# A change to a kernel

A Trainium2 kernel in Tile. Each change is traced through the code before it is run; then its result is given, and at the end why.

## The reference

~~~python
import numpy as np
def setup_inputs():
    return {
        "x": np.random.randn(8192, 8192).astype(np.float32),
    }
def reference(x: np.ndarray) -> np.ndarray:
    return np.std(x, axis=1)
import numpy as _np_drawn
_drawn = setup_inputs
def setup_inputs():
    _np_drawn.random.seed(6380020)
    return _drawn()
~~~

## The kernel

This version passes the check below.

~~~python
from contextlib import ExitStack
import concourse.bass as bass
import concourse.tile as tile
from concourse import bass_utils, mybir
from concourse._compat import with_exitstack
FP32 = mybir.dt.float32
ACTF = mybir.ActivationFunctionType
ALU = mybir.AluOpType
@with_exitstack
def kernel_body(
    ctx: ExitStack,
    tc: tile.TileContext,
    x: bass.AP,
    out: bass.AP,
):
    ctx.enter_context(tc.tile_critical(sync_engine=mybir.EngineType.Pool))
    nc = tc.nc
    P = nc.NUM_PARTITIONS
    R, C = x.shape
    N = float(C)
    F = nc.vector.BN_STATS_FMAX
    SD = nc.vector.BN_STATS_DIM
    AX = mybir.AxisListType.X
    TR = 4
    E = 16
    G = (R // P - TR) // 2
    GA = (R // P - E) // 2
    B0 = 2 * (G - 1)
    T0 = 2 * GA * P
    xg = x[0:T0, :].rearrange("(g p j) m -> g p (j m)", g=GA, p=P, j=2)
    xe = x[T0:R, :].rearrange("(p e) m -> p (e m)", p=P)
    xg = [xg[g] for g in range(GA)] + [xe[:, 2 * k * C:2 * (k + 1) * C] for k in range(G - GA)]
    xt_rows = [xe[:, (E - TR + t) * C:(E - TR + t + 1) * C] for t in range(TR)]
    out_g = out[0:T0].rearrange("(g q) -> g q", q=2 * P)
    out_e = out[T0:R].rearrange("(p e) -> p e", p=P)
    ACT_ROW = 3072
    N_D = float(C - ACT_ROW)
    H = C // 2
    pieces = [(3072, 768), (1536, 1024), (1024, 0), (1024, 512), (512, 0), (512, 0), (256, 0), (256, 0)]
    def sb(name, shape, dt=FP32):
        return ctx.enter_context(nc.sbuf_tensor(name, shape, dt))[:]
    def sem(name):
        return ctx.enter_context(nc.semaphore(name))
    NBUF = 3
    buf = [sb(f"x{i}", [P, 2 * C]) for i in range(NBUF)]
    dump = sb("dump", [P, C], mybir.dt.uint8)
    s_all = sb("s_all", [P, 2 * G + TR])
    q_all = sb("q_all", [P, 2 * G + TR])
    half = sb("half", [P, 2])
    agg = sb("agg", [P, 2 * G + TR - 1 - B0, 2])
    ident = sb("ident", [P, P])
    cinv = sb("cinv", [P, 1])
    nd = sb("nd", [P, 1])
    vN = sb("vN", [P, 2 * G])
    m2 = sb("m2", [P, 2 * G])
    u, w, uq, wq = (sb(n, [P, TR]) for n in ("u", "w", "uq", "wq"))
    t3 = sb("t3", [P, TR - 1])
    warm = sb("warm", [P, 1])
    fin = sb("fin", [P, 2])
    std_e = sb("std_e", [P, E])
    std_g = sb("std_g", [GA, P, 2])
    n_act = sum(1 for _, a in pieces if a)
    n_bn = sum(-(-(n - a) // F) for n, a in pieces)
    tri = sb("tri", [P, 3 * n_act + n_bn * SD])
    q_p = sb("q_p", [P, n_act])
    m_p = sb("m_p", [P, n_act])
    bns = [sb(f"bn{i}", [P, (C - ACT_ROW) // F * SD]) for i in range(2)]
    ps_g = ctx.enter_context(nc.psum_tensor("ps_g", [GA, 2, P], FP32))[:]
    class Line:
        def __init__(self, eng, name):
            self.eng, self.sem, self.n = eng, sem(name), 0
        def did(self, ins):
            ins.then_inc(self.sem, 1)
            self.n += 1
            return self.n
        def need(self, line, n):
            self.eng.wait_ge(line.sem, n)
    V = Line(nc.vector, "v")
    A = Line(nc.scalar, "a")
    Q = Line(nc.gpsimd, "q")
    T = Line(nc.tensor, "t")
    free, token, row_done, squared = sem("free"), sem("token"), sem("row_done"), sem("squared")
    lane = [sem(f"lane{i}") for i in range(NBUF)]
    NT = 4 + len(pieces)
    tail = [sem(f"tail{i}") for i in range(NT)]
    done_g, done_e = sem("done_g"), sem("done_e")
    def landed(g):
        return lane[g % NBUF], 16 * (g // NBUF + 1)
    xl, xa, xb = (buf[k % NBUF] for k in (G - 1, G, G + 1))
    for eng in (nc.vector, nc.scalar):
        eng.addr_align(128, offset=0, max_nops=0)
    def load(dst, src, s):
        nc.sync.dma_start(out=dst, in_=src).then_inc(s, 16)
    for g in range(G):
        if g >= NBUF:
            nc.sync.wait_ge(free, g - NBUF + 1)
        load(buf[g % NBUF], xg[g], lane[g % NBUF])
    nc.sync.wait_ge(free, G - NBUF + 1)
    for i, t in enumerate((0, 1)):
        load(xa[:, i * C:(i + 1) * C], xt_rows[t], tail[i])
    nc.sync.wait_ge(free, G - NBUF + 2)
    for h in range(2):
        load(xb[:, h * H:(h + 1) * H], xt_rows[2][:, h * H:(h + 1) * H], tail[2 + h])
    c0 = 0
    for i, (n, _) in enumerate(pieces):
        load(xb[:, C + c0:C + c0 + n], xt_rows[3][:, c0:c0 + n], tail[4 + i])
        c0 += n
    def q_op(op, *args, **kw):
        Q.need(Q, Q.n)
        return Q.did(op(*args, **kw))
    q_warm = Q.did(nc.gpsimd.memset(warm, 1.0))
    Q.did(nc.gpsimd.memset(ident, 1.0))
    q_ident = q_op(nc.gpsimd.affine_select, out=ident, in_=ident, compare_op=ALU.is_equal,
                   fill=0.0, base=0, pattern=[[-1, P]], channel_multiplier=1)
    Q.did(nc.gpsimd.memset(cinv, 1.0 / N))
    Q.did(nc.gpsimd.memset(nd, N_D))
    for j, a in enumerate(a for _, a in pieces if a):
        Q.did(nc.gpsimd.memset(tri[:, 3 * j:3 * j + 1], float(a)))
    v_group = []
    for g in range(G - 1):
        nc.vector.wait_ge(*landed(g))
        v_group.append(V.did(nc.vector.reduce_sum(
            out=s_all[:, 2 * g:2 * g + 2],
            in_=buf[g % NBUF].rearrange("p (j m) -> p j m", j=2), axis=AX)))
    def squash(src, n, func, acc, scale=1.0):
        A.need(A, A.n)
        return nc.scalar.activation(out=dump[:, 0:n], in_=src, func=func, scale=scale, accum_out=acc)
    LOOPS = (G - 1) // NBUF
    A.need(Q, q_warm)
    A.did(nc.scalar.activation(out=warm, in_=warm, func=ACTF.Sqrt))
    with nc.scalar.Fori(0, LOOPS * 2 * NBUF, 2 * NBUF) as col:
        for b in range(NBUF):
            nc.scalar.wait_ge(token, 1)
            nc.scalar.nop().then_inc(token, -1)
            for j in range(2):
                squash(buf[b][:, j * C:(j + 1) * C], C, ACTF.Square,
                       q_all[:, bass.ds(col + (2 * b + j), 1)]).then_inc(row_done, 1)
                nc.scalar.wait_ge(row_done, 1)
                nc.scalar.nop().then_inc(row_done, -1)
            nc.scalar.nop().then_inc(squared, 1)
    a_group = {}
    for g in range(LOOPS * NBUF, G - 1):
        nc.scalar.wait_ge(*landed(g))
        for j in range(2):
            a_group[g] = A.did(squash(buf[g % NBUF][:, j * C:(j + 1) * C], C, ACTF.Square,
                                      q_all[:, 2 * g + j:2 * g + j + 1]))
    a_groups = A.n
    for g in range(G - 1):
        if g < LOOPS * NBUF:
            nc.tensor.wait_ge(*landed(g))
            nc.tensor.nop().then_inc(token, 1)
        T.need(V, v_group[g])
        if g in a_group:
            T.need(A, a_group[g])
        else:
            nc.tensor.wait_ge(squared, g + 1)
        nc.tensor.nop().then_inc(free, 1)
    def bn_cols(bn, k, src):
        n = src.shape[1]
        for d0 in range(0, n, F):
            V.did(nc.vector.bn_stats(out=bn[:, k * SD:(k + 1) * SD], in_=src[:, d0:min(n, d0 + F)]))
            k += 1
        return k
    def aggregated(out_ap, bn):
        V.need(V, V.n)
        return V.did(nc.vector.bn_aggr(out=out_ap, in_=bn))
    def shared(r, parts):
        bn = bns[r % 2]
        k = 0
        for i, (src, arrived) in enumerate(parts):
            a = ACT_ROW // len(parts)
            qa, sa = (q_all[:, r:r + 1], s_all[:, r:r + 1]) if i == 0 else (half[:, 1:2], half[:, 0:1])
            nc.scalar.wait_ge(*arrived)
            A.did(squash(src[:, 0:a], a, ACTF.Square, qa))
            A.did(squash(src[:, 0:a], a, ACTF.Copy, sa))
            nc.vector.wait_ge(*arrived)
            k = bn_cols(bn, k, src[:, a:src.shape[1]])
        aggregated(agg[:, r - B0, :], bn)
    def joined(out_ap, r0, r1):
        n = r1 - r0
        ndb = nd.to_broadcast((P, n))
        cb = cinv.to_broadcast((P, n))
        dm, dv = agg[:, r0 - B0:r1 - B0, 0], agg[:, r0 - B0:r1 - B0, 1]
        u_, w_ = uq[:, 0:n], wq[:, 0:n]
        q_op(nc.gpsimd.tensor_mul, u_, dm, dm)
        q_op(nc.gpsimd.tensor_add, u_, u_, dv)
        q_op(nc.gpsimd.tensor_mul, u_, u_, ndb)
        q_op(nc.gpsimd.tensor_add, u_, u_, q_all[:, r0:r1])
        q_op(nc.gpsimd.tensor_mul, w_, dm, ndb)
        q_op(nc.gpsimd.tensor_add, w_, w_, s_all[:, r0:r1])
        q_op(nc.gpsimd.tensor_mul, w_, w_, w_)
        q_op(nc.gpsimd.tensor_mul, w_, w_, cb)
        return q_op(nc.gpsimd.tensor_sub, out_ap, u_, w_)
    def v_op(op, *args, **kw):
        V.need(V, V.n)
        return V.did(op(*args, **kw))
    last = landed(G - 1)
    V.need(A, a_groups)
    v_op(nc.vector.scalar_tensor_tensor, out=m2[:, 0:B0], in0=s_all[:, 0:B0], scalar=1.0 / N,
         in1=s_all[:, 0:B0], op0=ALU.mult, op1=ALU.mult)
    v_op(nc.vector.tensor_sub, vN[:, 0:B0], q_all[:, 0:B0], m2[:, 0:B0])
    shared(B0, [(xl[:, 0:C], last)])
    shared(B0 + 1, [(xl[:, C:2 * C], last)])
    a_pair = A.n
    shared(2 * G, [(xa[:, 0:C], (tail[0], 16))])
    V.need(A, a_pair)
    dm, dv = agg[:, 0:2, 0], agg[:, 0:2, 1]
    u_, w_ = u[:, 0:2], w[:, 0:2]
    v_op(nc.vector.tensor_mul, u_, dm, dm)
    v_op(nc.vector.tensor_add, u_, u_, dv)
    v_op(nc.vector.scalar_tensor_tensor, out=u_, in0=u_, scalar=N_D, in1=q_all[:, B0:2 * G],
         op0=ALU.mult, op1=ALU.add)
    V.did(nc.vector.scalar_tensor_tensor(out=w_, in0=dm, scalar=N_D, in1=s_all[:, B0:2 * G],
                                         op0=ALU.mult, op1=ALU.add))
    v_op(nc.vector.scalar_tensor_tensor, out=w_, in0=w_, scalar=1.0 / N, in1=w_,
         op0=ALU.mult, op1=ALU.mult)
    v_groups = v_op(nc.vector.tensor_sub, vN[:, B0:2 * G], u_, w_)
    vg = vN[:, 0:2 * GA].rearrange("p (g j) -> p g j", j=2)
    T.need(V, v_groups)
    T.need(Q, q_ident)
    for j in range(2):
        T.did(nc.tensor.transpose(ps_g[:, j, :], vg[:, :, j], ident))
    shared(2 * G + 1, [(xa[:, C:2 * C], (tail[1], 16))])
    A.need(T, T.n)
    for j in range(2):
        a_std = A.did(nc.scalar.activation(out=std_g[:, :, j], in_=ps_g[:, j, :], func=ACTF.Sqrt,
                                           scale=1.0 / N))
    A.did(nc.scalar.activation(out=std_e[:, 0:E - TR], in_=vN[:, 2 * GA:2 * G], func=ACTF.Sqrt,
                               scale=1.0 / N))
    nc.sync.wait_ge(A.sem, a_std)
    nc.sync.dma_start(out=out_g, in_=std_g.rearrange("g p j -> g (p j)")).then_inc(done_g, 16)
    r = 2 * G + 2
    shared(r, [(xb[:, 0:H], (tail[2], 16)), (xb[:, H:C], (tail[3], 16))])
    v_blocks, a_blocks = V.n, A.n
    c0, k, j = C, 0, 0
    for i, (n, a) in enumerate(pieces):
        src = xb[:, c0:c0 + n]
        if a:
            cnt, mean, m2v = (tri[:, 3 * j + e:3 * j + e + 1] for e in range(3))
            nc.scalar.wait_ge(tail[4 + i], 16)
            A.did(squash(src[:, 0:a], a, ACTF.Copy, mean, scale=1.0 / a))
            A.did(squash(src[:, 0:a], a, ACTF.Square, q_p[:, j:j + 1]))
            if j == 0:
                Q.need(V, v_blocks)
                Q.need(A, a_blocks)
                q_op(nc.gpsimd.tensor_add, s_all[:, r:r + 1], s_all[:, r:r + 1], half[:, 0:1])
                q_op(nc.gpsimd.tensor_add, q_all[:, r:r + 1], q_all[:, r:r + 1], half[:, 1:2])
                q_t3 = joined(t3, 2 * G, r + 1)
            Q.need(A, A.n)
            q_op(nc.gpsimd.tensor_mul, m_p[:, j:j + 1], mean, mean)
            q_op(nc.gpsimd.tensor_mul, m_p[:, j:j + 1], m_p[:, j:j + 1], cnt)
            q_op(nc.gpsimd.tensor_sub, m2v, q_p[:, j:j + 1], m_p[:, j:j + 1])
            j += 1
        nc.vector.wait_ge(tail[4 + i], 16)
        k = bn_cols(tri[:, 3 * n_act:], k, src[:, a:n])
        c0 += n
    A.need(Q, q_t3)
    A.did(nc.scalar.activation(out=std_e[:, E - TR:E - 1], in_=t3, func=ACTF.Sqrt, scale=1.0 / N))
    V.need(Q, Q.n)
    v_fin = aggregated(fin, tri)
    A.need(V, v_fin)
    A.did(nc.scalar.activation(out=std_e[:, E - 1:E], in_=fin[:, 1:2], func=ACTF.Sqrt))
    nc.sync.wait_ge(A.sem, A.n)
    nc.sync.dma_start(out=out_e, in_=std_e).then_inc(done_e, 16)
    nc.sync.wait_ge(done_g, 16)
    nc.sync.wait_ge(done_e, 16)
_INS = ['x']
_OUTS = [((8192,), 'float32')]
def kernel(**inputs):
    import numpy as _np
    import concourse.bacc as _bacc
    import concourse.tile as _tile
    from concourse import mybir as _mybir
    from concourse.bass_utils import run_bass_kernel_spmd as _run
    nc = _bacc.Bacc("TRN2", target_bir_lowering=False, num_devices=1)
    arrays, args = {}, []
    for name in _INS:
        a = _np.ascontiguousarray(inputs[name])
        if a.dtype.kind in "iu":
            a = a.astype(_np.int64)
        arrays[f"in_{name}_dram"] = a
        args.append(nc.dram_tensor(f"in_{name}_dram", a.shape, _mybir.dt.from_np(a.dtype), kind="ExternalInput").ap())
    for i, (shape, dtype) in enumerate(_OUTS):
        dt = _mybir.dt.from_np(_np.dtype(dtype))
        args.append(nc.dram_tensor(f"out_{i}_dram", shape, dt, kind="ExternalOutput").ap())
    with _tile.TileContext(nc) as tc:
        kernel_body(tc, *args)
    r = _run(nc, [arrays], core_ids=[0])
    got = tuple(r.results[0][f"out_{i}_dram"] for i in range(len(_OUTS)))
    return got[0]
~~~

## The check

Each version is built for the chip and then run in the instruction-level simulator with its race detector on. The run must end, and the outputs must be finite and agree with the reference within bounds. A version can fail by a data race, a semaphore race, a deadlock, NaN or inf, wrong values, a read of memory that it has not written, or a refusal by the build. The simulator fills memory that was never written with NaN and refuses most reads of bytes that still belong to an earlier tile. Tile gives a tile its slot at its first write; tiles of one tag take their slots in the order in which the code first writes them, while other ready work may be reordered; a deadlock over slots is found when the kernel is built. The race detector takes semaphore waits and drains, with what follows from them, as order. Queue order serves between TensorE's matmuls and transposes, except in the row-tile case below; on another engine it does not order a compute instruction's write after an earlier compute instruction's read, whatever the distance. It also counts as data races, when nothing orders them, two engines on one PSUM bank and 32-partition quadrant, reads included; two matmuls from different row tiles of one tiling mode into one bank and quadrant; and two Pool instructions in which different Q7 cores both read or both write the same 16 partitions, the cores being counted from each operand's start partition. A wait on an engine's compute instruction covers its earlier compute instructions. Most reads of SBUF or PSUM bytes last written under another tensor's name are refused, padding included.

## Change 1, to the kernel above

~~~diff
--- before.py
+++ after.py
@@ -13,8 +13,9 @@
     x: bass.AP,
     out: bass.AP,
 ):
+    nc = tc.nc
+    nc.vector.addr_align(128, offset=0, max_nops=0)
     ctx.enter_context(tc.tile_critical(sync_engine=mybir.EngineType.Pool))
-    nc = tc.nc
     P = nc.NUM_PARTITIONS
     R, C = x.shape
     N = float(C)
@@ -34,9 +35,8 @@
     out_g = out[0:T0].rearrange("(g q) -> g q", q=2 * P)
     out_e = out[T0:R].rearrange("(p e) -> p e", p=P)
     ACT_ROW = 3072
-    N_D = float(C - ACT_ROW)
     H = C // 2
-    pieces = [(3072, 768), (1536, 1024), (1024, 0), (1024, 512), (512, 0), (512, 0), (256, 0), (256, 0)]
+    pieces = [(3072, 1024), (2048, 1024), (1024, 0), (1024, 512), (512, 0), (256, 0), (256, 0)]
     def sb(name, shape, dt=FP32):
         return ctx.enter_context(nc.sbuf_tensor(name, shape, dt))[:]
     def sem(name):
@@ -44,27 +44,19 @@
     NBUF = 3
     buf = [sb(f"x{i}", [P, 2 * C]) for i in range(NBUF)]
     dump = sb("dump", [P, C], mybir.dt.uint8)
-    s_all = sb("s_all", [P, 2 * G + TR])
-    q_all = sb("q_all", [P, 2 * G + TR])
-    half = sb("half", [P, 2])
-    agg = sb("agg", [P, 2 * G + TR - 1 - B0, 2])
+    s_all, q_all, m2g, vN = (sb(n, [P, 2 * G]) for n in ("s_all", "q_all", "m2g", "vN"))
+    agg = sb("agg", [P, TR + 1, 2])
+    fin = sb("fin", [P, 2])
     ident = sb("ident", [P, P])
-    cinv = sb("cinv", [P, 1])
-    nd = sb("nd", [P, 1])
-    vN = sb("vN", [P, 2 * G])
-    m2 = sb("m2", [P, 2 * G])
-    u, w, uq, wq = (sb(n, [P, TR]) for n in ("u", "w", "uq", "wq"))
-    t3 = sb("t3", [P, TR - 1])
     warm = sb("warm", [P, 1])
-    fin = sb("fin", [P, 2])
     std_e = sb("std_e", [P, E])
     std_g = sb("std_g", [GA, P, 2])
-    n_act = sum(1 for _, a in pieces if a)
-    n_bn = sum(-(-(n - a) // F) for n, a in pieces)
-    tri = sb("tri", [P, 3 * n_act + n_bn * SD])
-    q_p = sb("q_p", [P, n_act])
-    m_p = sb("m_p", [P, n_act])
-    bns = [sb(f"bn{i}", [P, (C - ACT_ROW) // F * SD]) for i in range(2)]
+    counts = [a for _, a in pieces if a]
+    def triples(name, cols, n):
+        return sb(name, [P, 3 * n + sum(-(-c // F) for c in cols) * SD])
+    tris = [triples(f"tri{i}", [C - ACT_ROW], 1) for i in range(TR)]
+    tri_h = triples("tri_h", [H - ACT_ROW // 2] * 2, 2)
+    tri = triples("tri", [n - a for n, a in pieces], len(counts))
     ps_g = ctx.enter_context(nc.psum_tensor("ps_g", [GA, 2, P], FP32))[:]
     class Line:
         def __init__(self, eng, name):
@@ -87,8 +79,6 @@
     def landed(g):
         return lane[g % NBUF], 16 * (g // NBUF + 1)
     xl, xa, xb = (buf[k % NBUF] for k in (G - 1, G, G + 1))
-    for eng in (nc.vector, nc.scalar):
-        eng.addr_align(128, offset=0, max_nops=0)
     def load(dst, src, s):
         nc.sync.dma_start(out=dst, in_=src).then_inc(s, 16)
     for g in range(G):
@@ -105,26 +95,25 @@
     for i, (n, _) in enumerate(pieces):
         load(xb[:, C + c0:C + c0 + n], xt_rows[3][:, c0:c0 + n], tail[4 + i])
         c0 += n
-    def q_op(op, *args, **kw):
-        Q.need(Q, Q.n)
-        return Q.did(op(*args, **kw))
     q_warm = Q.did(nc.gpsimd.memset(warm, 1.0))
     Q.did(nc.gpsimd.memset(ident, 1.0))
-    q_ident = q_op(nc.gpsimd.affine_select, out=ident, in_=ident, compare_op=ALU.is_equal,
-                   fill=0.0, base=0, pattern=[[-1, P]], channel_multiplier=1)
-    Q.did(nc.gpsimd.memset(cinv, 1.0 / N))
-    Q.did(nc.gpsimd.memset(nd, N_D))
-    for j, a in enumerate(a for _, a in pieces if a):
-        Q.did(nc.gpsimd.memset(tri[:, 3 * j:3 * j + 1], float(a)))
+    Q.need(Q, Q.n)
+    q_ident = Q.did(nc.gpsimd.affine_select(out=ident, in_=ident, compare_op=ALU.is_equal,
+                                            fill=0.0, base=0, pattern=[[-1, P]],
+                                            channel_multiplier=1))
+    for t, cs in (*((t, [ACT_ROW]) for t in tris), (tri_h, [ACT_ROW // 2] * 2),
+                  (tri, counts)):
+        for j, a in enumerate(cs):
+            q_counts = Q.did(nc.gpsimd.memset(t[:, 3 * j:3 * j + 1], float(a)))
     v_group = []
     for g in range(G - 1):
         nc.vector.wait_ge(*landed(g))
         v_group.append(V.did(nc.vector.reduce_sum(
             out=s_all[:, 2 * g:2 * g + 2],
             in_=buf[g % NBUF].rearrange("p (j m) -> p j m", j=2), axis=AX)))
-    def squash(src, n, func, acc, scale=1.0):
-        A.need(A, A.n)
-        return nc.scalar.activation(out=dump[:, 0:n], in_=src, func=func, scale=scale, accum_out=acc)
+    def squash(src, n, func, acc, to=None, **kw):
+        return nc.scalar.activation(out=dump[:, 0:n] if to is None else to, in_=src, func=func,
+                                    accum_out=acc, **kw)
     LOOPS = (G - 1) // NBUF
     A.need(Q, q_warm)
     A.did(nc.scalar.activation(out=warm, in_=warm, func=ACTF.Sqrt))
@@ -142,6 +131,7 @@
     for g in range(LOOPS * NBUF, G - 1):
         nc.scalar.wait_ge(*landed(g))
         for j in range(2):
+            A.need(A, A.n)
             a_group[g] = A.did(squash(buf[g % NBUF][:, j * C:(j + 1) * C], C, ACTF.Square,
                                       q_all[:, 2 * g + j:2 * g + j + 1]))
     a_groups = A.n
@@ -155,109 +145,68 @@
         else:
             nc.tensor.wait_ge(squared, g + 1)
         nc.tensor.nop().then_inc(free, 1)
-    def bn_cols(bn, k, src):
-        n = src.shape[1]
-        for d0 in range(0, n, F):
-            V.did(nc.vector.bn_stats(out=bn[:, k * SD:(k + 1) * SD], in_=src[:, d0:min(n, d0 + F)]))
-            k += 1
-        return k
-    def aggregated(out_ap, bn):
-        V.need(V, V.n)
-        return V.did(nc.vector.bn_aggr(out=out_ap, in_=bn))
-    def shared(r, parts):
-        bn = bns[r % 2]
-        k = 0
-        for i, (src, arrived) in enumerate(parts):
-            a = ACT_ROW // len(parts)
-            qa, sa = (q_all[:, r:r + 1], s_all[:, r:r + 1]) if i == 0 else (half[:, 1:2], half[:, 0:1])
-            nc.scalar.wait_ge(*arrived)
-            A.did(squash(src[:, 0:a], a, ACTF.Square, qa))
-            A.did(squash(src[:, 0:a], a, ACTF.Copy, sa))
+    class Row:
+        def __init__(self, tri, counts):
+            self.tri, self.counts, self.j, self.k = tri, counts, 0, 3 * len(counts)
+        def take(self, src, a, arrived):
+            n = src.shape[1]
+            if a:
+                assert self.counts[self.j] == a
+                mean, m2 = (self.tri[:, 3 * self.j + e:3 * self.j + e + 1] for e in (1, 2))
+                nc.scalar.wait_ge(*arrived)
+                A.did(squash(src[:, 0:a], a, ACTF.Copy, mean, scale=1.0 / a))
+                A.need(A, A.n)
+                A.did(squash(src[:, 0:a], a, ACTF.Square, m2, to=src[:, 0:a], scale=-1.0, bias=mean))
+                self.j += 1
             nc.vector.wait_ge(*arrived)
-            k = bn_cols(bn, k, src[:, a:src.shape[1]])
-        aggregated(agg[:, r - B0, :], bn)
-    def joined(out_ap, r0, r1):
-        n = r1 - r0
-        ndb = nd.to_broadcast((P, n))
-        cb = cinv.to_broadcast((P, n))
-        dm, dv = agg[:, r0 - B0:r1 - B0, 0], agg[:, r0 - B0:r1 - B0, 1]
-        u_, w_ = uq[:, 0:n], wq[:, 0:n]
-        q_op(nc.gpsimd.tensor_mul, u_, dm, dm)
-        q_op(nc.gpsimd.tensor_add, u_, u_, dv)
-        q_op(nc.gpsimd.tensor_mul, u_, u_, ndb)
-        q_op(nc.gpsimd.tensor_add, u_, u_, q_all[:, r0:r1])
-        q_op(nc.gpsimd.tensor_mul, w_, dm, ndb)
-        q_op(nc.gpsimd.tensor_add, w_, w_, s_all[:, r0:r1])
-        q_op(nc.gpsimd.tensor_mul, w_, w_, w_)
-        q_op(nc.gpsimd.tensor_mul, w_, w_, cb)
-        return q_op(nc.gpsimd.tensor_sub, out_ap, u_, w_)
-    def v_op(op, *args, **kw):
-        V.need(V, V.n)
-        return V.did(op(*args, **kw))
-    last = landed(G - 1)
+            for d0 in range(a, n, F):
+                V.did(nc.vector.bn_stats(out=self.tri[:, self.k:self.k + SD],
+                                         in_=src[:, d0:min(n, d0 + F)]))
+                self.k += SD
+            self.a = A.n
+        def aggregate(self, out_ap):
+            V.need(A, self.a)
+            V.need(V, V.n)
+            return V.did(nc.vector.bn_aggr(out=out_ap, in_=self.tri[:, 0:self.k]))
     V.need(A, a_groups)
-    v_op(nc.vector.scalar_tensor_tensor, out=m2[:, 0:B0], in0=s_all[:, 0:B0], scalar=1.0 / N,
-         in1=s_all[:, 0:B0], op0=ALU.mult, op1=ALU.mult)
-    v_op(nc.vector.tensor_sub, vN[:, 0:B0], q_all[:, 0:B0], m2[:, 0:B0])
-    shared(B0, [(xl[:, 0:C], last)])
-    shared(B0 + 1, [(xl[:, C:2 * C], last)])
-    a_pair = A.n
-    shared(2 * G, [(xa[:, 0:C], (tail[0], 16))])
-    V.need(A, a_pair)
-    dm, dv = agg[:, 0:2, 0], agg[:, 0:2, 1]
-    u_, w_ = u[:, 0:2], w[:, 0:2]
-    v_op(nc.vector.tensor_mul, u_, dm, dm)
-    v_op(nc.vector.tensor_add, u_, u_, dv)
-    v_op(nc.vector.scalar_tensor_tensor, out=u_, in0=u_, scalar=N_D, in1=q_all[:, B0:2 * G],
-         op0=ALU.mult, op1=ALU.add)
-    V.did(nc.vector.scalar_tensor_tensor(out=w_, in0=dm, scalar=N_D, in1=s_all[:, B0:2 * G],
-                                         op0=ALU.mult, op1=ALU.add))
-    v_op(nc.vector.scalar_tensor_tensor, out=w_, in0=w_, scalar=1.0 / N, in1=w_,
-         op0=ALU.mult, op1=ALU.mult)
-    v_groups = v_op(nc.vector.tensor_sub, vN[:, B0:2 * G], u_, w_)
+    V.need(V, V.n)
+    V.did(nc.vector.scalar_tensor_tensor(out=m2g[:, 0:B0], in0=s_all[:, 0:B0], scalar=1.0 / N, in1=s_all[:, 0:B0],
+                                         op0=ALU.mult, op1=ALU.mult))
+    V.need(V, V.n)
+    v_groups = V.did(nc.vector.tensor_sub(vN[:, 0:B0], q_all[:, 0:B0], m2g[:, 0:B0]))
     vg = vN[:, 0:2 * GA].rearrange("p (g j) -> p g j", j=2)
     T.need(V, v_groups)
     T.need(Q, q_ident)
     for j in range(2):
         T.did(nc.tensor.transpose(ps_g[:, j, :], vg[:, :, j], ident))
-    shared(2 * G + 1, [(xa[:, C:2 * C], (tail[1], 16))])
-    A.need(T, T.n)
-    for j in range(2):
-        a_std = A.did(nc.scalar.activation(out=std_g[:, :, j], in_=ps_g[:, j, :], func=ACTF.Sqrt,
-                                           scale=1.0 / N))
-    A.did(nc.scalar.activation(out=std_e[:, 0:E - TR], in_=vN[:, 2 * GA:2 * G], func=ACTF.Sqrt,
-                               scale=1.0 / N))
+    V.need(Q, q_counts)
+    A.need(A, A.n)
+    last = landed(G - 1)
+    parts = [[(xl[:, 0:C], ACT_ROW, last)], [(xl[:, C:2 * C], ACT_ROW, last)],
+             [(xa[:, 0:C], ACT_ROW, (tail[0], 16))], [(xa[:, C:2 * C], ACT_ROW, (tail[1], 16))],
+             [(xb[:, h * H:(h + 1) * H], ACT_ROW // 2, (tail[2 + h], 16)) for h in range(2)]]
+    for r, ps in enumerate(parts):
+        row = Row(tris[r] if r < TR else tri_h, [a for _, a, _ in ps])
+        for p in ps:
+            row.take(*p)
+        v_rows = row.aggregate(agg[:, r, :])
+        if r == 1:
+            A.need(T, T.n)
+            for j in range(2):
+                a_std = A.did(nc.scalar.activation(out=std_g[:, :, j], in_=ps_g[:, j, :],
+                                                   func=ACTF.Sqrt, scale=1.0 / N))
+            A.did(nc.scalar.activation(out=std_e[:, 0:E - TR - 2], in_=vN[:, 2 * GA:B0],
+                                       func=ACTF.Sqrt, scale=1.0 / N))
     nc.sync.wait_ge(A.sem, a_std)
     nc.sync.dma_start(out=out_g, in_=std_g.rearrange("g p j -> g (p j)")).then_inc(done_g, 16)
-    r = 2 * G + 2
-    shared(r, [(xb[:, 0:H], (tail[2], 16)), (xb[:, H:C], (tail[3], 16))])
-    v_blocks, a_blocks = V.n, A.n
-    c0, k, j = C, 0, 0
+    row = Row(tri, counts)
+    c0 = C
     for i, (n, a) in enumerate(pieces):
-        src = xb[:, c0:c0 + n]
-        if a:
-            cnt, mean, m2v = (tri[:, 3 * j + e:3 * j + e + 1] for e in range(3))
-            nc.scalar.wait_ge(tail[4 + i], 16)
-            A.did(squash(src[:, 0:a], a, ACTF.Copy, mean, scale=1.0 / a))
-            A.did(squash(src[:, 0:a], a, ACTF.Square, q_p[:, j:j + 1]))
-            if j == 0:
-                Q.need(V, v_blocks)
-                Q.need(A, a_blocks)
-                q_op(nc.gpsimd.tensor_add, s_all[:, r:r + 1], s_all[:, r:r + 1], half[:, 0:1])
-                q_op(nc.gpsimd.tensor_add, q_all[:, r:r + 1], q_all[:, r:r + 1], half[:, 1:2])
-                q_t3 = joined(t3, 2 * G, r + 1)
-            Q.need(A, A.n)
-            q_op(nc.gpsimd.tensor_mul, m_p[:, j:j + 1], mean, mean)
-            q_op(nc.gpsimd.tensor_mul, m_p[:, j:j + 1], m_p[:, j:j + 1], cnt)
-            q_op(nc.gpsimd.tensor_sub, m2v, q_p[:, j:j + 1], m_p[:, j:j + 1])
-            j += 1
-        nc.vector.wait_ge(tail[4 + i], 16)
-        k = bn_cols(tri[:, 3 * n_act:], k, src[:, a:n])
+        row.take(xb[:, c0:c0 + n], a, (tail[4 + i], 16))
         c0 += n
-    A.need(Q, q_t3)
-    A.did(nc.scalar.activation(out=std_e[:, E - TR:E - 1], in_=t3, func=ACTF.Sqrt, scale=1.0 / N))
-    V.need(Q, Q.n)
-    v_fin = aggregated(fin, tri)
+    A.need(V, v_rows)
+    A.did(nc.scalar.activation(out=std_e[:, E - TR - 2:E - 1], in_=agg[:, :, 1], func=ACTF.Sqrt))
+    v_fin = row.aggregate(fin)
     A.need(V, v_fin)
     A.did(nc.scalar.activation(out=std_e[:, E - 1:E], in_=fin[:, 1:2], func=ACTF.Sqrt))
     nc.sync.wait_ge(A.sem, A.n)
~~~

### Trace

1. The hunks in order.
 - `addr_align` moves ahead of `tile_critical` and now covers VectorE only.
 - `N_D` goes, and `pieces` becomes seven entries.
 - Buffers: `s_all`, `q_all`, `m2g` and `vN` at 60 columns; `agg` [P,5,2]; four `tris`, plus `tri_h` and `tri`. `half`, `cinv`, `nd`, `u`, `w`, `t3`, `q_p`, `m_p` and `bns` go.
 - Pool: `q_op` goes; count memsets go into every triple buffer.
 - `squash` loses `A.need(A, A.n)` and gains `to` and `**kw`; the trailing-group loop gets the wait itself.
 - `shared`, `joined` and the Pool arithmetic are replaced by class `Row`, and the order of transposes, rows and square roots changes.

2. Constants. R/P = 64, TR = 4, E = 16, so G = 30, GA = 24 and B0 = 58. `xl` is buf[2], `xa` is buf[0] and `xb` is buf[1]. LOOPS = 29//3 = 9, so groups 0 to 26 run in the Fori and groups 27 and 28 run after it.

3. `addr_align` with `max_nops=0` touches no tensor and no semaphore in the printed lines. What it does outside the critical section is not printed, and the Trainium skill does not say. The call itself was already in the passing code; only its position and the ScalarE call differ. This stays an open but small risk.

4. Pieces: 3072+2048+1024+1024+512+256+256 = 8192 = C. NT = 4 + 7 = 11, so tail[4] to tail[10] exist, one for each load. `counts` = [1024, 1024, 512].

5. Triple widths, with F taken as 512 and SD as 6. The same expressions produce and consume these widths, so the consistency does not depend on the numbers.
 - `tris`: 3 + 10·6 = 63. Row starts k at 3, and ten bn_stats end it at 63.
 - `tri_h`: 6 + (5+5)·6 = 66. k runs from 6 to 66.
 - `tri`: the remainders 2048, 1024, 1024, 512, 512, 256, 256 give 4+2+2+1+1+1+1 = 12 stats, so 9 + 72 = 81.
 Aggregation reads `self.tri[:, 0:self.k]`, which is entirely covered by counts, means, m2 columns and stats. The old final aggregation already mixed hand-made triples with stats.

6. Space in bytes per partition. The three bufs take 196,608 and `dump` 8,192, together 204,800. The four 60-column buffers take 960, `agg` 40, `fin` 8, `ident` 512, `warm` 4, `std_e` 64, `std_g` 1,024, `tris` 1,008, `tri_h` 264 and `tri` 324. That is 4,208 more, 209,008 in all, against about 212,992 usable. Rounding each small buffer up to 32 bytes adds only a few hundred bytes, so it fits.

7. Does the lost wait in `squash` expose `dump`? In the Fori each squash is followed by `nc.scalar.wait_ge(row_done, 1)`, which waits for that very instruction. The removed wait was for A >= 1, the warm-up on `warm`, which shares no bytes with `dump`. In groups 27 and 28, `A.need(A, A.n)` precedes each squash. Before the rows, `A.need(A, A.n)` covers the last of those. No pair is open here.

8. `dump` inside `Row.take`: Copy writes `dump`, then `A.need(A, A.n)`, then Square writes `src[:, 0:a]`. The next take's Copy writes `dump` again without a wait on that Square, but Square never touches `dump`, and the preceding Copy was already waited for. In the r == 1 block the square roots write `std_g` and `std_e` only.

9. Square in place: `to=src[:, 0:a]`, input the same AP, `bias=mean`, `scale=-1.0`. Copy's read of those bytes and its accumulated `mean` are both covered by the intervening wait. VectorE reads `src[:, a:n]`, which is disjoint: with a = 3072, ACT writes columns 0:3072 and stats begin at 3072; in `tri_h` the halves split at 1536. DMA into src finished through `arrived`, and no later load targets these ranges. `xa` loads wait for free >= 28, which includes group 27 on buf[0]; `xb` loads wait for 29, which includes group 28 on buf[1]. A float scale with a [P,1] bias is a legal ScalarE form, as the Trainium skill's page on activation LUTs describes.

10. Arithmetic. Copy with scale 1/a accumulates the mean; Square accumulates sum (mean − x)², which is what the old `m2v` computed as q − mean²·cnt. The count column holds float(a), and the assert matches `counts[j]` with a in order. Output 1 of the aggregate is the variance, so the last square roots need no 1/N.

11. Counts to VectorE. `V.need(Q, q_counts)` names the last memset and precedes every aggregate. The memsets hit column 3j only; ACT writes 3j+1 and 3j+2; stats lie beyond. All Pool operands start at partition 0, so core ranges agree. The affine_select keeps its wait on the memset of `ident`.

12. Aggregates. `V.need(A, self.a)` holds A.n as of the last take, so it covers every mean and m2; `V.need(V, V.n)` covers the stats. For `tri`, pieces without an ACT part still update `self.a`. Each row has its own triple buffer, so the old alternation between two `bns` needs no replacement.

13. Group statistics. `V.need(A, a_groups)` and `V.need(V, V.n)` precede the read of s_all and q_all[:, 0:58]; the subtraction waits for `m2g`. All 58 columns were written, by groups 0 to 28. Transposes read vN[:, 0:48] after `T.need(V, v_groups)` and `T.need(Q, q_ident)`. ACT reads PSUM and vN[:, 48:58] after `A.need(T, T.n)`, which carries the VectorE order with it. One bank, with no engine overlapping.

14. Output columns. vN 48:58 gives ten values into std_e[:, 0:10]. The five agg rows are e = 10, 11 (group 29) and 12, 13, 14, into std_e[:, 10:15], after `A.need(V, v_rows)`. `fin` goes to column 15. The count is sixteen and the order matches `xe`.

15. Could a cycle form? ACT at r == 1 waits for T, which waits for `v_groups`, issued on VectorE before any row aggregate. VectorE's row aggregates wait for ACT rows that need only loads and earlier work. ACT's late wait on `v_rows` comes after all pieces' ACT work, and `v_rows` depends only on ACT's row work. The SP queue waits for `a_std` only after all loads are issued. No cycle appears.

16. Forecast: a pass. The riskiest new access is the in-place Square over `src[:, 0:a]` with the freshly accumulated bias; `A.need(A, A.n)` between Copy and Square closes it. The remaining doubt is `addr_align` outside the critical section.

Verdict before the run: it passes the check (chance of passing: 87 in 100).

### Result

The version passed the check. It also gave the right result on a Trainium2 chip.

## Why change 1 passed

A near version failed with a data race:

~~~text
RaceCondition: Single-core race (core 0)
WRITE(tri0) without proper synchronization with prior op READ(tri0) which is DVE instruction #42, but this WRITE is only synchronized with DVE instructions through #31.
Prior Instruction I-412 : DVE BNStatsAggregate wait:S[v]>=41 out=[dt.float32@agg_set:[[10, 128], [1, 2]]] in=[dt.float32@tri0_set:[[63, 128], [1, 63]]]  update:S[v]++1
Current Instruction I-436 : ACT Activation wait:S[tail0]>=16 out=[dt.uint8@dump_set:[[8192, 128], [1, 3072]], dt.float32@tri0_set+1:[[63, 128], [1, 1]]] in=[dt.float32@x0_set:[[16384, 128], [1, 3072]], 0, 0.0003255208333333333, 0] func=ActivationFunctionType.Copy  update:S[a]++1
~~~

From that version to this one:

~~~diff
--- before.py
+++ after.py
@@ -55,5 +55,5 @@
     def triples(name, cols, n):
         return sb(name, [P, 3 * n + sum(-(-c // F) for c in cols) * SD])
-    tris = [triples(f"tri{i}", [C - ACT_ROW], 1) for i in range(2)]
+    tris = [triples(f"tri{i}", [C - ACT_ROW], 1) for i in range(TR)]
     tri_h = triples("tri_h", [H - ACT_ROW // 2] * 2, 2)
     tri = triples("tri", [n - a for n, a in pieces], len(counts))
@@ -102,5 +102,5 @@
                                             fill=0.0, base=0, pattern=[[-1, P]],
                                             channel_multiplier=1))
-    for t, cs in ((tris[0], [ACT_ROW]), (tris[1], [ACT_ROW]), (tri_h, [ACT_ROW // 2] * 2),
+    for t, cs in (*((t, [ACT_ROW]) for t in tris), (tri_h, [ACT_ROW // 2] * 2),
                   (tri, counts)):
         for j, a in enumerate(cs):
@@ -187,5 +187,5 @@
              [(xb[:, h * H:(h + 1) * H], ACT_ROW // 2, (tail[2 + h], 16)) for h in range(2)]]
     for r, ps in enumerate(parts):
-        row = Row(tris[r % 2] if r < 4 else tri_h, [a for _, a, _ in ps])
+        row = Row(tris[r] if r < TR else tri_h, [a for _, a, _ in ps])
         for p in ps:
             row.take(*p)
~~~

The easiest place to break was the reuse of a triple buffer across rows. In `Row.take`, ScalarE now writes the mean and m2 columns straight into the buffer that VectorE's `bn_aggr` reads. ScalarE waits only for `arrived` and for itself. Its latest link to VectorE before row 2 is `A.need(T, T.n)` (the loads' waits on `free` reach only the group sums), which leads through `T.need(V, v_groups)` to VectorE instruction 31: 29 sums, then two group operations.

The near version picked `tris[r % 2]`. Row 0's ten `bn_stats` are instructions 32 to 41, and its aggregate, #42, reads all 63 columns of `tri0`. Row 2's Copy waits on `tail0` and writes `tri0` column 1. The message names this pair and says the write is synchronized only through #31. Row 3 against row 1 on `tri1` likely had the same gap; no message names it.

Here `tris[r] if r < TR else tri_h`, with `range(TR)` buffers and a count memset for each, means no triple column is rewritten after its aggregate.

The earlier kernel did alternate `bns[r % 2]`, safely: only VectorE wrote those, and the next row's `V.need(V, V.n)` covered the earlier aggregate. The rule, that a write after another engine's read needs a wait, comes from the message.

The trace in hindsight. Step 12 decided it: "Each row has its own triple buffer". It did not say why two would fail, and step 16 ranked the in-place Square as riskiest instead. That access is closed by `A.need(A, A.n)`, as step 9 found. Step 5 took F = 512 and SD = 6 without a printed value; the message's 63-column `tri0` and its #42, ten stats after #31, agree with both. Step 3 left the moved `addr_align` open; this version's simulator pass and right result on the chip settle that it did no harm here.

To carry over. When a change lets a second engine write into a buffer that alternates between rows, check that its write waits for the other engine's last read of that slot, or that each row has its own slot; waits on its own inputs cover it only where they lead back to that read.
